# A change to a kernel

A Trainium2 kernel in Tile for eight cores. Each change is traced through the code before it is run; then its result is given, and at the end why.

## The inputs

From the reference program:

~~~python
D_MODEL = 1024
BATCH = 1
SEQ = 128
DEPTH = 1
DEC_BATCH = 1
DEC_SEQ = 1024
PAST_LEN = 128
GRID_W = 64
D_RNN = 1024
N_LRU_HEADS = 4
LRU_HEAD_DIM = D_RNN // N_LRU_HEADS
LRU_C = 8.0
CONV_W = 4
CONV_LEFT = 2
CONV_RIGHT = 1
D_FNET = 512
N_FNET_GROUPS = 8
FNET_GROUP_DIM = D_FNET // N_FNET_GROUPS
N_IN = 2 * D_RNN + D_FNET + 2 * D_MODEL
D_FF = ((8 * D_MODEL + 3 * 256 - 1) // (3 * 256)) * 256
EPS = 1e-6
kernel_name = "hybrid_rglru_fnet_diffusion_step"
_drawn_inputs = setup_float32
def setup_float32(seed: int = 0) -> dict:
    key = jax.random.key(0)
    ks = jax.random.split(key, 26)
    f32 = jnp.float32
    nrm = lambda k, s, sc: jax.random.normal(k, s, f32) * sc
    u = jax.random.uniform(ks[15], (DEPTH, 2, D_RNN), f32, minval=0.9, maxval=0.999)
    a0 = u ** (1.0 / LRU_C)
    lru_lambda = jnp.log(a0) - jnp.log1p(-a0)
    return {
        "x_prompt": nrm(ks[0], (BATCH, SEQ, D_MODEL), 1.0),
        "x_sample": nrm(ks[1], (DEC_BATCH, DEC_SEQ, D_MODEL), 1.0),
        "state_lru": nrm(ks[2], (DEC_BATCH, DEPTH, 2, D_RNN), 0.5),
        "c": nrm(ks[3], (DEC_BATCH, D_MODEL), 1.0),
        "c_ctx": nrm(ks[4], (D_MODEL,), 1.0),
        "norm1_g": 1.0 + nrm(ks[5], (DEPTH, D_MODEL), 0.02),
        "norm2_g": 1.0 + nrm(ks[6], (DEPTH, D_MODEL), 0.02),
        "ada_w": nrm(ks[7], (DEPTH, D_MODEL, 6 * D_MODEL), 0.02),
        "ada_b": nrm(ks[8], (DEPTH, 6 * D_MODEL), 0.02),
        "w_in": nrm(ks[9], (DEPTH, D_MODEL, N_IN), D_MODEL ** -0.5),
        "b_in": nrm(ks[10], (DEPTH, N_IN), 0.02),
        "conv_w": nrm(ks[11], (DEPTH, CONV_W, D_RNN), CONV_W ** -0.5),
        "conv_b": nrm(ks[12], (DEPTH, D_RNN), 0.02),
        "lru_wa": nrm(ks[13], (DEPTH, 2, N_LRU_HEADS, LRU_HEAD_DIM, LRU_HEAD_DIM), LRU_HEAD_DIM ** -0.5),
        "lru_ba": nrm(ks[14], (DEPTH, 2, D_RNN), 0.02),
        "lru_wx": nrm(ks[16], (DEPTH, 2, N_LRU_HEADS, LRU_HEAD_DIM, LRU_HEAD_DIM), LRU_HEAD_DIM ** -0.5),
        "lru_bx": nrm(ks[17], (DEPTH, 2, D_RNN), 0.02),
        "lru_lambda": lru_lambda,
        "w_lru_out": nrm(ks[18], (DEPTH, D_RNN, D_MODEL), D_RNN ** -0.5),
        "w_fnet_out": nrm(ks[19], (DEPTH, D_FNET, D_MODEL), D_FNET ** -0.5),
        "w_out": nrm(ks[20], (DEPTH, D_MODEL, D_MODEL), D_MODEL ** -0.5),
        "ffn_w_in": nrm(ks[21], (DEPTH, D_MODEL, 2 * D_FF), D_MODEL ** -0.5),
        "ffn_w_out": nrm(ks[22], (DEPTH, D_FF, D_MODEL), D_FF ** -0.5),
        "final_g": 1.0 + nrm(ks[23], (D_MODEL,), 0.02),
    }
def setup_float32(seed=0):
    import zlib
    import numpy as np
    out = dict(_drawn_inputs(seed))
    spreads = {}
    factors = {'norm1_g': 4.608, 'norm2_g': 7.801, 'lru_ba': 8.0, 'lru_bx': 7.469, 'final_g': 2.907}
    for name, (base, spread) in spreads.items():
        noise = np.random.default_rng([zlib.crc32(name.encode()), seed]).standard_normal(out[name].shape)
        drawn = base * np.exp(spread * noise) if base else spread * noise
        out[name] = __import__('jax').numpy.asarray(drawn.astype(out[name].dtype))
    for name, factor in factors.items():
        out[name] = (out[name] * factor).astype(out[name].dtype)
    return out
def setup_inputs():
    return {k: jnp.asarray(v).astype(jnp.bfloat16) for k, v in setup_float32(0).items()}
~~~

## The kernel

This version passes the check below.

~~~python
import ml_dtypes
import numpy as np
from concourse import mybir
import concourse.bass as bass
from concourse.libnrt import PhysicalAddress
from concourse.replica_groups import get_dma_mask_from_physical, logical_to_physical_core_id
AF = mybir.ActivationFunctionType
OP = mybir.AluOpType
F32 = mybir.dt.float32
BF = mybir.dt.bfloat16
GROUPS = [list(range(8))]
D = 1024
EPS = 1e-6
KB = 1024
def input_shard_spec():
    ch = ("core_a", "core_b", "hbm")
    hd = ("core_a", "core_b")
    return {
        "conv_w": (None, None, ch),
        "conv_b": (None, ch),
        "lru_wa": (None, None, hd, None, "hbm"),
        "lru_wx": (None, None, hd, None, "hbm"),
        "lru_ba": (None, None, ch),
        "lru_bx": (None, None, ch),
        "lru_lambda": (None, None, ch),
        "state_lru": (None, None, None, ch),
    }
def _constants():
    c = np.zeros((128, 9, 128), np.float64)
    n = np.arange(128)
    th = 2 * np.pi * np.outer(n, n) / 128
    c[:, 0] = np.cos(th)
    c[:, 1] = -np.sin(th)
    r, w8 = n // 8, n % 8
    th = 2 * np.pi * np.outer(r, r) / 16
    same = (w8[:, None] == w8[None, :])
    c[:, 2] = np.cos(th) * same
    c[:, 3] = -np.sin(th) * same
    d = np.arange(64)
    th = 2 * np.pi * np.outer(d, d) / 64
    co, si = np.cos(th), np.sin(th)
    for o in (0, 64):
        c[:64, 4, o:o + 64], c[64:, 4, o:o + 64] = co, si
        c[:64, 5, o:o + 64], c[64:, 5, o:o + 64] = -si, co
    for b in (0, 64):
        c[b:b + 64, 6, b:b + 64] = co
        c[b:b + 64, 7, b:b + 64] = si
    c[:, 8] = np.eye(128)
    return c.reshape(128, 1152).astype(ml_dtypes.bfloat16)
def _parity():
    m = np.zeros((8, 128, 2), np.float32)
    for r in range(8):
        o = (r % 2) * 64
        m[r, o:o + 64, 0] = (128 * 64) ** -0.5
        m[r, o:o + 64, 1] = 1.0 / 256.0
    return m
def _mask(arm, src, dst):
    base = arm.logical - arm.logical % 8
    return get_dma_mask_from_physical(*[logical_to_physical_core_id(base + r, arm.node_id_4) for r in (src, dst)])
def _target(arm, rank):
    r = arm.logical % 8
    pa = PhysicalAddress.from_phys(logical_to_physical_core_id(arm.logical - r + rank, arm.node_id_4), node_id=arm.node_id_4)
    return dict(pid=pa.pnc, routing_id=pa.rid, dma_engine_mask=_mask(arm, r, rank))
def kernel(tc, ins, outs):
    nc = tc.nc
    E = mybir.EngineType
    with tc.sbuf_pool(name="small", bufs=1) as S, tc.sbuf_pool(name="big", bufs=1) as B, \
            tc.psum_pool(name="ps", bufs=6) as PS, tc.psum_pool(name="ps2", bufs=2) as PS2, \
            nc.allow_non_contiguous_dma(reason="small strided loads"), \
            tc.manual_schedule():
        _body(tc, ins, outs, S, B, PS, PS2)
def _body(tc, ins, outs, S, B, PS, PS2):
    nc = tc.nc
    pe, act, dve, pool, sp = nc.tensor, nc.scalar, nc.vector, nc.gpsimd, nc.sync
    pid = nc.partition_id()
    half = pid % 2
    SYNC = mybir.DependencyInfo(mybir.DependencyClass.Sync, mybir.DependencyReason.DATA)
    def after(later, earlier):
        tc.add_manual_dep(later.ins, earlier.ins.name, SYNC, reason="keep the DMA queues short")
    def big(shape, dt, off, name, **kw):
        return B.tile(shape, dt, offset=off, name=name, **kw)
    def bank(shape, dt=F32):
        return PS.tile(shape, dt, name="mm")
    def sbank(shape, dt=F32):
        return PS2.tile(shape, dt, name="sm")
    WL, WO, WF, XT = 132 * KB, 148 * KB, 164 * KB, 172 * KB
    aXO = 36 * KB
    aDIR = 52 * KB
    aXR = aDIR + 27648
    aXC = aXR + 2336
    aXN = 88 * KB
    aW = aXN + 18432
    aG = aW + 9216
    aWX = aG + 9216
    aDG = aWX + 2048
    aFX = aDG + 1024
    M1 = S.tile([128, 8, 4], F32, name="M1")
    M2 = S.tile([128, 8, 8], F32, name="M2")
    xg = [big([128, 8, 2, 144], BF, aDIR + 4608 * h, "xg%d" % h) for h in range(4)]
    first = tc.collective(replica_groups=GROUPS, shared_outs=[M1[:]] + [x[:] for x in xg], sems=5)
    c = first.__enter__()
    one = S.tile([128, 1], F32, name="one")
    dve.memset(one[:], 1.0)
    brows = ins["b_in"][0].rearrange("(r p) -> r p", p=128)
    V1 = S.tile([32, 128], BF, name="V1")
    V2 = S.tile([32, 128], BF, name="V2")
    dve.memset(V1[:], 0.0)
    vrow, nrow = {}, [0, 0]
    def vload(key, src, n, w=0, eng=None):
        r = nrow[w]
        (eng or pool).dma_start(out=(V1, V2)[w][r:r + n, :], in_=src)
        vrow[key] = (w, r)
        nrow[w] += n
    warm = S.tile([128, 1], F32, name="warm")
    cc = S.tile([128, 2, 8], BF, name="cc")
    act.dma_start(out=cc[:, 0, :], in_=ins["c_ctx"].rearrange("(p k) -> p k", k=8))
    act.dma_start(out=cc[:, 1, :], in_=ins["c"][0].rearrange("(p k) -> p k", k=8))
    act.activation(warm[:], one[:], AF.Tanh)
    cst = S.tile([128, 9, 128], BF, name="cst")
    const_dram = nc.inline_tensor(_constants(), name="dft_table")
    par_dram = nc.inline_tensor(_parity(), name="parity_table")
    F128r, F128i, Ar, Ai, Bre, Bim, Dr, Di, ident = [cst[:, i, :] for i in range(9)]
    xo_s = big([128, D], BF, aXO, "xo_s")
    xo_p = big([128, D], BF, aXO + 2 * KB, "xo_p")
    dve.memset(xo_p[:], 0.0)
    xn = [big([128, 2, 144], BF, aXO + 4 * KB + 576 * h, "xn%d" % h) for h in range(4)]
    aw1 = big([128, 8, 256], BF, aXO + 7 * KB, "aw1")
    aw2 = big([128, 8, 512], BF, aDIR + 18432, "aw2")
    adar = ins["ada_w"][0].rearrange("(p k) n -> p k n", k=8)
    W = big([128, 8, 576], BF, aW, "W")
    winr = ins["w_in"][0].rearrange("(k p) n -> p k n", p=128)
    wax = big([128, 2, 2, 2, 128], BF, aWX, "wax")
    def load_w(c0, n, o):
        return sp.dma_start(out=W[:, :, o:o + n], in_=winr[:, :, bass.ds(c0, n)])
    sp.dma_start(out=xo_s[:], in_=ins["x_sample"][0, bass.ds(pid * 128, 128), :])
    sp.dma_start(out=xo_p[0:16], in_=ins["x_prompt"][0, bass.ds(pid * 16, 16), :])
    sp.dma_start(out=aw1[:], in_=adar[:, :, bass.ds(pid * 256, 256)])
    sp.dma_start(out=cst[:].rearrange("p a b -> p (a b)"), in_=const_dram[:, :])
    load_w(pid * 128, 128, 0)
    vload("g1", ins["norm1_g"][0].rearrange("(k p) -> k p", p=128), 8, eng=sp)
    vload("cw", ins["conv_w"][0], 4, eng=sp)
    vload("cb", ins["conv_b"][:, :], 1, eng=sp)
    vload("ba", ins["lru_ba"][0], 2, eng=sp)
    vload("bxg", ins["lru_bx"][0], 2, eng=sp)
    vload("lam", ins["lru_lambda"][0], 2, eng=sp)
    load_w(pid * 128 + 1024, 128, 128)
    ab = S.tile([128, 768], BF, name="ab")
    dve.memset(ab[:], 0.0)
    dve.memset(V2[:], 0.0)
    vload("st", ins["state_lru"][0, 0], 2, 1, sp)
    vload("by", brows[bass.ds(pid + 8, 1)], 1, 1, sp)
    vload("bga", brows[bass.ds(pid + 20, 1)], 1, 1, sp)
    vload("bgb", brows[bass.ds(pid + 28, 1)], 1, 1, sp)
    vload("g2", ins["norm2_g"][0].rearrange("(k p) -> k p", p=128), 8, 1, sp)
    vload("fg", ins["final_g"].rearrange("(k p) -> k p", p=128), 8, 1, sp)
    bfc = nrow[1]
    sp.dma_start(out=V2[bfc:bfc + 1, 0:64], in_=ins["b_in"][:, bass.ds(pid * 64 + 2048, 64)])
    sp.dma_start(out=ab[0:1, 256:768], in_=ins["ada_b"][:, bass.ds(pid * 512 + 2048, 512)])
    pm = S.tile([128, 2], F32, name="pm")
    sp.dma_start(out=pm[:], in_=par_dram[bass.ds(pid, 1)].rearrange("o p f -> (o p) f"))
    pool.dma_start(out=ab[0:1, 0:256], in_=ins["ada_b"][:, bass.ds(pid * 256, 256)])
    vload("bx", brows[bass.ds(pid, 1)], 1)
    ones = S.tile([1, 128], BF, name="ones")
    dve.memset(ones[:], 1.0)
    onesq = S.tile([128, 128], BF, name="onesq")
    dve.memset(onesq[:], 1.0)
    mh = S.tile([128, 1], F32, name="mh")
    dve.memset(mh[:], -0.5)
    qb = S.tile([128, 1], F32, name="qb")
    dve.memset(qb[:], 0.25)
    epst = S.tile([128, 1], F32, name="epst")
    dve.memset(epst[:], EPS)
    xr = big([128, 1158], BF, aXR, "xr")
    for o, n in ((0, 2), (130, 3), (1157, 1)):
        dve.memset(xr[:, o:o + n], 0.0)
    def rsqrt(dst, src):
        dve.tensor_scalar(dst, src, 1.0 / D, EPS, OP.mult, OP.add)
        pool.tensor_tensor(dst, dst, mh[0:dst.shape[0], 0:1].to_broadcast(list(dst.shape)), OP.pow)
    jA = big([128, 512], BF, aXO + 11 * KB, "jA")
    jD = big([128, 512], BF, aXO + 13 * KB, "jD")
    ss = S.tile([128, 4], F32, name="ss")
    rs = S.tile([128, 2], F32, name="rs")
    dve.memset(ss[:], 1.0)
    th = S.tile([128, 2, 8], F32, name="th")
    act.activation(th[:], cc[:], AF.Tanh, scale=0.5)
    cs = S.tile([128, 8, 2], BF, name="cs")
    cs32 = S.tile([128, 2, 8], F32, name="cs32")
    dve.scalar_tensor_tensor(cs32[:], th[:], 1.0, cc[:], OP.add, OP.mult)
    dve.tensor_scalar_mul(cs[:].rearrange("p k v -> p v k"), cs32[:], 0.5)
    for j, (x, m) in enumerate(((xo_s, 128), (xo_p, 16))):
        a, b = x[0:m, 0:512], x[0:m, 512:1024]
        act.activation(jA[0:m], a, AF.Square, accum_out=ss[0:m, j:j + 1])
        dve.scalar_tensor_tensor(jD[0:m], b, 1.0, b, OP.mult, OP.mult, accum_out=ss[0:m, 2 + j:3 + j])
    dve.tensor_add(ss[:, 0:2], ss[:, 0:2], ss[:, 2:4])
    rsqrt(rs[:], ss[:, 0:2])
    dgs = S.tile([128, 128], BF, name="dgs")
    dgp = S.tile([128, 16], BF, name="dgp")
    dve.tensor_scalar_mul(dgs[:], ident, rs[:, 0:1])
    dve.tensor_scalar_mul(dgp[:], ident[:, 0:16], rs[:, 1:2])
    def fill(n):
        ps = bank([128, 4, 128])
        for _ in range(n):
            pe.matmul(ps[:], onesq[:], onesq[:].unsqueeze(1).to_broadcast([128, 4, 128]), start=True, stop=True)
    fill(15)
    mod1 = S.tile([128, 4], F32, name="mod1")
    mod2 = S.tile([128, 8], F32, name="mod2")
    def ada(aw, ntn, o, mod):
        ps = sbank([128, ntn, 2])
        for nt in range(ntn):
            for kt in range(8):
                pe.matmul(ps[:, nt, :], aw[:, kt, nt * 128:(nt + 1) * 128], cs[:, kt, :], start=(kt == 0), stop=False)
            pe.matmul(ps[:, nt, :], ab[:, o + nt * 128:o + (nt + 1) * 128], onesq[:, 0:2], start=False, stop=True)
        dve.tensor_copy(mod[:], ps[:].rearrange("p a b -> p (a b)"))
    ada(aw1, 2, 0, mod1)
    for h in range(4):
        ps = bank([128, 2, 144])
        for j in range(2):
            k = h * 2 + j
            pe.matmul(ps[:, j, 16:144], xo_s[:, k * 128:(k + 1) * 128], dgs[:], start=True, stop=True)
            pe.matmul(ps[:, j, 0:16], xo_p[:, k * 128:(k + 1) * 128], dgp[:], start=True, stop=True)
        if h % 2 == 0:
            act.copy(xn[h][:], ps[:])
        else:
            dve.tensor_copy(xn[h][:], ps[:])
    VT = [S.tile([128, 32], F32, name="VT%d" % w) for w in range(2)]
    def vtrans(w):
        vps = sbank([128, 32], BF)
        pe.transpose(vps[:], (V1, V2)[w][:], ident[0:32, 0:32])
        dve.tensor_copy(VT[w][:], vps[:])
    def vcol(key, n=1, o=0):
        w, r = vrow[key]
        return VT[w][:, r + o:r + o + n]
    vtrans(0)
    fill(7)
    incs = []
    pairs = [(M1, mod1, "R p f -> S p R f")] + [(o, i, "R p k t -> S p R k t") for o, i in zip(xg, xn)]
    for k, (o, i, p) in enumerate(pairs):
        incs.append(c.remote_dma_broadcast_einops(o[:], i[:], remote_sem=c.sems[k], repeat=p))
    for k, (o, i, p) in enumerate(pairs):
        c.wait_inc(c.sems[k], incs[k], acquire=[o[:]])
    first.__exit__(None, None, None)
    bulk, chained = [], [True]
    def bulk_load(out, in_):
        i = sp.dma_start(out=out, in_=in_)
        if len(bulk) < 3:
            after(i, conv_done)
        depth = 3 if len(bulk) < 12 else 2
        if len(bulk) >= 3 and chained[0]:
            after(i, bulk[-depth])
        bulk.append(i)
        return i
    load_w(pid * 128 + 2560, 128, 256)
    diag = big([128, 4, 128], BF, aDG, "diag")
    for k in range(4):
        pool.tensor_scalar_mul(diag[:, k, :], ident, vcol("cw", 1, k))
    sq = S.tile([128, 6], F32, name="sq")
    act.activation(sq[:, 0:2], vcol("lam", 2), AF.Abs)
    act.activation(sq[:, 2:4], sq[:, 0:2], AF.Exp, scale=-1.0)
    act.activation(sq[:, 4:6], sq[:, 2:4], AF.Ln, bias=1.0)
    act.activation(warm[:], one[:], AF.Tanh)
    M1v = M1[:].rearrange("p r (n v) -> p v (r n)", v=2)
    M2v = M2[:].rearrange("p r (n v) -> p v (r n)", v=2)
    G1 = S.tile([128, 2, 8], F32, name="G1")
    sh = S.tile([128, 2, 8], F32, name="sh")
    for v in range(2):
        dve.scalar_tensor_tensor(G1[:, v, :], M1v[:, v, 8:16], 1.0, vcol("g1", 8), OP.add, OP.mult)
    modp = dve.tensor_copy(sh[:], M1v[:, :, 0:8])
    after(load_w(pid * 64 + 2048, 64, 512), modp)
    for g, nm in enumerate(("lru_wa", "lru_wx")):
        for kt, hv in ((0, half), (1, 1 - half)):
            sp.dma_start(out=wax[:, kt, :, g, :], in_=ins[nm][0, :, 0, bass.ds(hv * 128, 128)].rearrange("d k n -> k d n"))
    sp.dma_start(out=aw2[:], in_=adar[:, :, bass.ds(pid * 512 + 2048, 512)])
    xnT = big([128, 8, 1152], BF, aXN, "xnT")
    for k in range(8):
        for v, sl, dl in ((0, slice(0, 16), slice(0, 128)), (1, slice(16, 144), slice(128, 1152))):
            src = xg[k // 2][:, :, k % 2, sl]
            dst = xnT[:, k, dl].rearrange("p (r t) -> p r t", r=8)
            if k in (3, 5, 7) and v == 1:
                act.activation(dst, src, AF.Identity, scale=G1[:, v, k:k + 1], bias=sh[:, v, k:k + 1])
            else:
                dve.tensor_scalar(dst, src, G1[:, v, k:k + 1], sh[:, v, k:k + 1], OP.mult, OP.add)
    s2 = S.tile([128, 2], F32, name="s2")
    mx = S.tile([128, 2], F32, name="mx")
    dve.tensor_scalar(mx[:], vcol("lam", 2), -1.0, 0.0, OP.mult, OP.max)
    dve.tensor_add(mx[:], mx[:], sq[:, 4:6])
    dve.tensor_scalar_mul(s2[:], mx[:], -4.0)
    hb = S.tile([128, 4], F32, name="hb")
    dve.tensor_scalar_mul(hb[:], vcol("ba", 4), 0.5)
    CH = ((0, 128, 0), (128, 512, 1), (640, 512, 1))
    def zmm(t, ch):
        t0, n, v = ch
        ps = bank([128, n])
        for kt in range(8):
            pe.matmul(ps[:], W[:, kt, t * 128:(t + 1) * 128], xnT[:, kt, t0:t0 + n], start=(kt == 0), stop=(kt == 7))
        return ps
    pss = [bank([128, n]) for t0, n, v in CH]
    psy = [bank([128, n]) for t0, n, v in CH]
    def zpart(t, pp, *kts):
        for kt in kts:
            for (t0, n, v), ps in zip(CH, pp):
                pe.matmul(ps[:], W[:, kt, t * 128:(t + 1) * 128], xnT[:, kt, t0:t0 + n], start=(kt == 0), stop=(kt == 7))
    xoT = S.tile([128, 8, 144], BF, name="xoT")
    def own_t(k0, k1):
        ps = sbank([128, k1 - k0, 144])
        for k in range(k0, k1):
            pe.matmul(ps[:, k - k0, 16:144], xo_s[:, k * 128:(k + 1) * 128], ident, start=True, stop=True)
            pe.matmul(ps[:, k - k0, 0:16], xo_p[:, k * 128:(k + 1) * 128], ident[:, 0:16], start=True, stop=True)
        return ps
    for h in range(4):
        zpart(0, pss, 2 * h, 2 * h + 1)
        zpart(1, psy, h)
    for j, ((t0, n, v), ps) in enumerate(zip(CH, pss)):
        o = t0 + (2 if v == 0 else 5)
        if j == 1:
            act.activation(xr[:, o:o + n], ps[:], AF.Identity, bias=vcol("bx"))
        else:
            dve.tensor_scalar_add(xr[:, o:o + n], ps[:], vcol("bx"))
    xo = big([128, 1152], BF, aXC, "xc_own")
    xp = big([128, 1152], BF, aXC + 2304, "xc_partner")
    for j, (t0, n, v) in enumerate(CH):
        o = t0 + (0 if v == 0 else 3)
        ps = bank([128, n])
        for k in range(4):
            pe.matmul(ps[:], diag[:, k, :], xr[:, o + k:o + k + n], start=(k == 0), stop=(k == 3))
        if j == 1:
            act.activation(xo[:, t0:t0 + n], ps[:], AF.Identity, bias=vcol("cb"))
        else:
            conv_done = dve.tensor_scalar_add(xo[:, t0:t0 + n], ps[:], vcol("cb"))
    with tc.collective(replica_groups=GROUPS, shared_outs=[xp[:]], sems=1, stream="pair") as c:
        for arm in tc.SwitchCoreId([mybir.EngineType.Pool]):
            t = _target(arm, (arm.logical % 8) ^ 1)
            assert t["dma_engine_mask"].bit_count() == 16
            c.remote_dma(xp[:], xo[:], remote_sem=c.sems[0], **t)
        c.wait_inc(c.sems[0], 16, acquire=[xp[:]])
    wl = big([128, 8, D], BF, WL, "wl")
    wo = big([128, 8, D], BF, WO, "wo")
    wf = big([128, 4, D], BF, WF, "wf")
    wfr = ins["w_fnet_out"][0].rearrange("(k p) n -> p k n", p=128)
    wlr = ins["w_lru_out"][0].rearrange("(k p) n -> p k n", p=128)
    wor = ins["w_out"][0].rearrange("(k p) n -> p k n", p=128)
    after(load_w(pid * 128 + 3584, 128, 384), conv_done)
    for t, r, n in ((wf, wfr, 4), (wl, wlr, 8), (wo, wor, 8)):
        for k in range(0, n, 2):
            bulk_load(t[:, k:k + 2, :], r[:, k:k + 2, :])
    ffr = ins["ffn_w_in"][0].rearrange("(k p) (u n) -> p k u n", p=128, u=2)
    fin = []
    NG = (3, 3, 3, 3, 3, 3, 2, 2)
    G0 = (0, 3, 6, 9, 12, 15, 18, 20)
    def load_fin(g):
        w = NG[g] * 128
        t = big([128, 8, 2, w], BF, G0[g] * 4 * KB, "fin%d" % g)
        for u in range(2):
            for k in (0, 4):
                n = 4
                bulk_load(t[:, k:k + n, u, :], ffr[:, k:k + n, u, G0[g] * 128:G0[g] * 128 + w])
        fin.append(t)
    for g in range(3):
        load_fin(g)
    gy = big([128, 8, 144], BF, aG, "gy")
    gat = big([128, 8, 144], BF, aG + 2304, "gat")
    gbt = big([128, 8, 144], BF, aG + 4608, "gbt")
    ft = big([128, 8, 144], BF, aG + 6912, "ft")
    def split(tl, ch):
        t0, n, v = ch
        if v == 0:
            return tl[:, :, 0:16]
        s = (t0 - 128) // 128
        return tl[:, s:s + n // 128, 16:144]
    def tok(ap, ch):
        return ap.rearrange("p (s t) -> p s t", t=16 if ch[2] == 0 else 128)
    zpart(1, psy, 4, 5)
    vtrans(1)
    zpart(1, psy, 6, 7)
    zbh = S.tile([128, 2], F32, name="zbh")
    dve.tensor_scalar_mul(zbh[:], vcol("bga", 2), 0.5)
    yx = big([128, 1152], F32, aXO + 4 * KB, "yx")
    yw = big([128, 1152], F32, aXO + 9 * KB, "yw")
    for (t0, n, v), ps in zip(CH, psy):
        dve.tensor_scalar_add(yx[:, t0:t0 + n], ps[:], vcol("by"))
    A_, GI, Q_, MU = [], [], [], []
    for d in range(2):
        o = aDIR + d * 13824
        A_.append(big([128, 1152], F32, o, "A%d" % d))
        Q_.append(big([128, 1152], F32, o + 4608, "Q%d" % d))
        GI.append(big([128, 1152], BF, o + 9216, "GI%d" % d))
        MU.append(big([128, 1152], BF, o + 11520, "MU%d" % d))
    def lru_tanh(d):
        for ch in CH:
            t0, n, v = ch
            sl = slice(t0, t0 + n)
            for g in range(2):
                ps = bank([128, n])
                for kt, src in ((0, xo), (1, xp)):
                    pe.matmul(ps[:], wax[:, kt, d, g, :], src[:, sl], start=(kt == 0), stop=(kt == 1))
                dst = A_[d] if g == 0 else GI[d]
                act.activation(dst[:, sl], ps[:], AF.Tanh, scale=0.5, bias=hb[:, 2 * g + d:2 * g + d + 1])
    def lru_act(d):
        act.activation(A_[d][:], A_[d][:], AF.Exp, scale=s2[:, d:d + 1], bias=s2[:, d:d + 1])
    def lru_in(d):
        dve.scalar_tensor_tensor(GI[d][:], GI[d][:], 1.0, xo[:], OP.add, OP.mult)
    def lru_q(d):
        dve.tensor_mul(Q_[d][:], A_[d][:], A_[d][:])
    xfT = big([64, 1152], BF, aFX, "xfT")
    def fproj(ch):
        t0, n, v = ch
        ps = bank([64, n])
        for kt in range(8):
            pe.matmul(ps[:], W[:, kt, 512:576], xnT[:, kt, t0:t0 + n], start=(kt == 0), stop=(kt == 7))
        dve.tensor_scalar_add(xfT[:, t0:t0 + n], ps[:], VT[1][0:64, bfc:bfc + 1])
    for k0, k1 in ((0, 3), (3, 6), (6, 8)):
        dve.tensor_copy(xoT[:, k0:k1, :], own_t(k0, k1)[:])
    fproj(CH[0])
    dve.tensor_mul(yw[:], yx[:], yx[:])
    dve.tensor_scalar(yw[:], yw[:], 0.044715, 1.0, OP.mult, OP.add)
    dve.tensor_mul(yw[:], yw[:], yx[:])
    pool.tensor_scalar_mul(yx[:], yx[:], 0.5)
    lru_tanh(0)
    ada(aw2, 4, 256, mod2)
    with tc.collective(replica_groups=GROUPS, shared_outs=[M2[:]], sems=1) as c:
        inc = c.remote_dma_broadcast_einops(M2[:], mod2[:], remote_sem=c.sems[0], repeat="R p f -> S p R f")
        c.wait_inc(c.sems[0], inc, acquire=[M2[:]])
    lru_act(0)
    lru_in(0)
    lru_q(0)
    lru_tanh(1)
    lru_act(1)
    xfs = big([128, 8, 64], BF, XT, "xfs")
    VTs = big([128, 16, 8, 8], BF, XT + KB, "VTs")
    U = big([128, 8, 2, 128], BF, XT + 3 * KB, "U")
    xfp = S.tile([128, 64], BF, name="xfp")
    VTp = S.tile([128, 128], BF, name="VTp")
    fproj(CH[1])
    lru_q(1)
    fproj(CH[2])
    ps_a1 = zmm(2, CH[1])
    def scan(d):
        dve.tensor_mul(GI[d][:], MU[d][:], GI[d][:])
        for sl, h0 in ((slice(0, 128), 0.0), (slice(128, 1152), vcol("st", 1, d))):
            a, b = A_[d][:, sl], GI[d][:, sl]
            if d == 1:
                a, b = a[:, ::-1], b[:, ::-1]
            dve.tensor_tensor_scan(b, a, b, h0, OP.mult, OP.add)
    def gate(t, tl, ch, ps):
        act.activation(split(tl, ch), tok(ps[:], ch), AF.Tanh, scale=0.5, bias=zbh[:, t - 2:t - 1])
    psx = sbank([128, 9, 64], BF)
    pe.transpose(psx[:, 8, :], xfT[:, 0:128], ident[0:64, 0:64])
    for j in range(8):
        pe.transpose(psx[:, j, :], xfT[:, 128 + j:1152:8], ident[0:64, 0:64])
    act.activation(MU[0][:], Q_[0][:], AF.Sqrt, scale=-0.25, bias=qb[:])
    act.activation(MU[1][:], Q_[1][:], AF.Sqrt, scale=-0.25, bias=qb[:])
    ps_a0 = zmm(2, CH[0])
    ps_a2 = zmm(2, CH[2])
    scan(0)
    lru_in(1)
    act.activation(yw[:], yw[:], AF.Tanh, scale=0.7978845608028654)
    act.copy(xfs[:], psx[:, 0:8, :])
    act.copy(xfp[:], psx[:, 8, :])
    gate(2, gat, CH[1], ps_a1)
    gate(2, gat, CH[0], ps_a0)
    yb = big([128, 1152], BF, aXO + 14 * KB - 512, "yb")
    pool.tensor_mul(yw[:], yw[:], yx[:])
    pool.tensor_add(yb[:], yw[:], yx[:])
    psv = sbank([128, 128])
    pe.matmul(psv[0:64, :], xfp[:], F128r, start=True, stop=True)
    pe.matmul(psv[64:128, :], xfp[:], F128i, start=True, stop=True)
    for h in range(2):
        ps = bank([128, 4, 128])
        for k in range(4):
            pe.matmul(ps[0:64, k, :], xfs[:, h * 4 + k, :], Ar, start=True, stop=True)
            pe.matmul(ps[64:128, k, :], xfs[:, h * 4 + k, :], Ai, start=True, stop=True)
        act.copy(VTs[:, :, :, h * 4:h * 4 + 4].rearrange("p r w j -> p j r w"),
                 ps[:].rearrange("p j (r w) -> p j r w", w=8))
    act.copy(VTp[:], psv[:])
    gate(2, gat, CH[2], ps_a2)
    gate(3, gbt, CH[0], zmm(3, CH[0]))
    B2 = cst[:, 4:6, :].rearrange("p a b -> p (a b)")
    for h in range(4):
        ps = bank([128, 2, 2, 128])
        for k in range(2):
            q = h * 2 + k
            pe.matmul(ps[:, k].rearrange("p a b -> p (a b)"),
                      VTs[:, 2 * q:2 * q + 2, :, :].rearrange("p r w j -> p (r w j)"), B2, start=True, stop=True)
        act.copy(U[:, h * 2:h * 2 + 2], ps[:])
    psp = sbank([128, 128])
    pe.matmul(psp[:], Bre, VTp[:], start=True, stop=True)
    act.activation(ft[:, :, 0:16], psp[:].rearrange("p (s t) -> p s t", t=16), AF.Copy, scale=pm[:, 0:1])
    gate(3, gbt, CH[1], zmm(3, CH[1]))
    scan(1)
    st_out = S.tile([128, 2], BF, name="st_out")
    dve.tensor_copy(st_out[:, 0:1], GI[0][:, 127:128])
    dve.tensor_copy(st_out[:, 1:2], GI[1][:, 0:1])
    dve.tensor_add(GI[0][:], GI[0][:], GI[1][:])
    dve.tensor_mul(gy[:, :, 0:16], yb[:, 0:128].rearrange("p (s t) -> p s t", t=16),
                   GI[0][:, 0:128].rearrange("p (s t) -> p s t", t=16))
    dve.tensor_mul(gy[:, :, 16:144], yb[:, 128:1152].rearrange("p (s t) -> p s t", t=128),
                   GI[0][:, 128:1152].rearrange("p (s t) -> p s t", t=128))
    for h in range(2):
        ps = bank([128, 4, 128])
        for k in range(4):
            q = h * 4 + k
            pe.matmul(ps[:, k, :], U[:, q, 0, :], Dr, start=True, stop=False)
            pe.matmul(ps[:, k, :], U[:, q, 1, :], Di, start=False, stop=True)
        if h:
            dve.tensor_scalar_mul(ft[:, h * 4:h * 4 + 4, 16:144], ps[:], pm[:, 1:2])
        else:
            act.activation(ft[:, h * 4:h * 4 + 4, 16:144], ps[:], AF.Copy, scale=pm[:, 1:2])
    gate(3, gbt, CH[2], zmm(3, CH[2]))
    act.activation(warm[:], one[:], AF.Sqrt)
    mr = S.tile([128, 8, 144], BF, name="mr")
    gar = S.tile([128, 8, 144], BF, name="gar")
    gbr = S.tile([128, 8, 144], BF, name="gbr")
    fr = S.tile([128, 8, 144], BF, name="fr")
    str_ = S.tile([128, 8, 2], BF, name="str_")
    order = ((gar, gat), (mr, gy), (fr, ft), (gbr, gbt))
    with tc.collective(replica_groups=GROUPS, shared_outs=[o[:] for o, i in order] + [str_[:]], sems=5) as c:
        incs = []
        for k, (o, i) in enumerate(order):
            incs.append(c.remote_dma_broadcast_einops(o[:], i[:], remote_sem=c.sems[k], rearrange="R p S t -> S p R t"))
        last = c.last_trigger
        incs.append(c.remote_dma_broadcast_einops(str_[:], st_out[:], remote_sem=c.sems[4], repeat="R p f -> S p R f"))
        for k, (o, i) in enumerate(order):
            c.wait_inc(c.sems[k], incs[k], acquire=[o[:]])
        c.wait_inc(c.sems[4], incs[4], acquire=[str_[:]])
    chained[0] = False
    for g in range(3, 8):
        load_fin(g)
        if g == 3:
            after(bulk[-4], last)
    fout = big([128, 22, D], BF, 88 * KB, "fout")
    for q in range(2):
        for k0 in range(0, 22, 4):
            k1 = min(k0 + 4, 22)
            bulk_load(fout[:, k0:k1, q * 512:(q + 1) * 512],
                      ins["ffn_w_out"][0, k0 * 128:k1 * 128, q * 512:(q + 1) * 512].rearrange("(k p) n -> p k n", p=128))
    EX = S.tile([128, 4, 8, 144], BF, name="EX")
    tmp2 = S.tile([128, 2, 8], F32, name="tmp2")
    for v in range(2):
        pool.tensor_scalar_add(tmp2[:, v, :], M2v[:, v, 16:24], 1.0)
        pool.tensor_mul(tmp2[:, v, :], tmp2[:, v, :], vcol("g2", 8))
    for e in range(4):
        for v, sl in ((0, slice(0, 16)), (1, slice(16, 144))):
            src = tmp2[:, v, :] if e == 2 else M2v[:, v, e * 8:(e + 1) * 8]
            n = sl.stop - sl.start
            pool.tensor_copy(EX[:, e, :, sl], src.unsqueeze(2).to_broadcast([128, 8, n]))
    gate1, shift2, scale2, gate2 = [EX[:, e] for e in range(4)]
    mb = big([128, 8, 144], BF, XT, "mb")
    mixin = big([128, 8, 144], BF, XT + 2304, "mixin")
    frp = big([128, 4, 144], BF, XT + 4608, "frp")
    G3 = ((0, 3), (3, 6), (6, 8))
    def colmm(lhs_fn, rhs_fn, nk, n0, n1, width=144):
        ps = bank([128, n1 - n0, width])
        for nt in range(n0, n1):
            for k in range(nk):
                pe.matmul(ps[:, nt - n0, :], lhs_fn(k, nt), rhs_fn(k), start=(k == 0), stop=(k == nk - 1))
        return ps
    def colmm_k(lhs_fn, rhs_fn, nk, groups, width=144):
        pss = [bank([128, n1 - n0, width]) for f, n0, n1 in groups]
        for k in range(nk):
            for (f, n0, n1), ps in zip(groups, pss):
                for nt in range(n0, n1):
                    pe.matmul(ps[:, nt - n0, :], lhs_fn(f, k, nt), rhs_fn(k), start=(k == 0 and nt == n0), stop=(k == nk - 1 and nt == n1 - 1))
        return pss
    pas = [colmm(lambda k, nt: wl[:, k, nt * 128:(nt + 1) * 128], lambda k: mr[:, k, :], 8, n0, n1) for n0, n1 in G3]
    fr2 = fr[:].rearrange("p (k two) t -> p k two t", two=2)
    dve.tensor_add(frp[:], fr2[:, :, 0, :], fr2[:, :, 1, :])
    for (n0, n1), pa in zip(G3, pas):
        dve.scalar_tensor_tensor(mixin[:, n0:n1, :], gar[:, n0:n1, :], 1.0, pa[:], OP.add, OP.mult)
    for n0, n1 in G3:
        pb = colmm(lambda k, nt: wf[:, k, nt * 128:(nt + 1) * 128], lambda k: frp[:, k, :], 4, n0, n1)
        dve.scalar_tensor_tensor(mb[:, n0:n1, :], gbr[:, n0:n1, :], 1.0, pb[:], OP.add, OP.mult)
        dve.tensor_add(mixin[:, n0:n1, :], mixin[:, n0:n1, :], mb[:, n0:n1, :])
    x1 = big([128, 8, 144], F32, WL, "x1")
    h2 = big([128, 8, 144], BF, WL + 4608, "h2")
    x1s = big([128, 8, 144], BF, WL + 13248, "x1s")
    xs = big([128, 8, 144], BF, XT, "xs")
    T1 = 80
    parts = ((0, T1), (T1, 144))
    R1 = S.tile([128, 144], F32, name="R1")
    def wo_mm(h, n0):
        c0, c1 = parts[h]
        return colmm_k(lambda f, k, nt: wo[:, k, nt * 128:(nt + 1) * 128], lambda k: mixin[:, k, c0:c1], 8,
                       ((0, n0, n0 + 4),), c1 - c0)[0]
    def x1_part(h, n0, ps):
        c0, c1 = parts[h]
        ns = slice(n0, n0 + 4)
        dve.scalar_tensor_tensor(x1[:, ns, c0:c1], ps[:], 0.5, gate1[:, ns, c0:c1], OP.mult, OP.mult)
        dve.tensor_add(x1[:, ns, c0:c1], x1[:, ns, c0:c1], xoT[:, ns, c0:c1])
        act.activation(x1s[:, ns, c0:c1], x1[:, ns, c0:c1], AF.Square)
    def sumsq(h):
        c0, c1 = parts[h]
        ps = sbank([128, c1 - c0])
        for k in range(8):
            pe.matmul(ps[:], onesq[:], x1s[:, k, c0:c1], start=(k == 0), stop=(k == 7))
        act.activation(R1[:, c0:c1], ps[:], AF.Sqrt, scale=1.0 / D, bias=epst[:])
    def xs_part(h, n0):
        c0, c1 = parts[h]
        ns = slice(n0, n0 + 4)
        dve.tensor_mul(xs[:, ns, c0:c1], x1[:, ns, c0:c1], scale2[:, ns, c0:c1])
    def h2_part(h):
        c0, c1 = parts[h]
        dve.reciprocal(R1[:, c0:c1], R1[:, c0:c1])
        for k0 in (0, 2, 4, 6):
            ks = slice(k0, k0 + 2)
            dve.tensor_mul(h2[:, ks, c0:c1], xs[:, ks, c0:c1], R1[:, c0:c1].unsqueeze(1).to_broadcast([128, 2, c1 - c0]))
            dve.tensor_add(h2[:, ks, c0:c1], h2[:, ks, c0:c1], shift2[:, ks, c0:c1])
    x1_part(0, 0, wo_mm(0, 0))
    x1_part(0, 4, wo_mm(0, 4))
    wb0, wb1 = wo_mm(1, 0), wo_mm(1, 4)
    xs_part(0, 0)
    xs_part(0, 4)
    sumsq(0)
    x1_part(1, 0, wb0)
    h2_part(0)
    x1_part(1, 4, wb1)
    fill(8)
    actt = big([128, 22, 144], BF, WL + 6912, "actt")
    ya = [[big([T1, 8, 512], BF, WO + 8 * KB * q, "ya0%d" % q) for q in range(2)]]
    def ffn(g, c0, c1, both):
        w = NG[g]
        lf = lambda u, k, nt: fin[g][:, k, u, nt * 128:(nt + 1) * 128]
        rf = lambda k: h2[:, k, c0:c1]
        if both:
            pu, pv = colmm_k(lf, rf, 8, ((0, 0, w), (1, 0, w)), c1 - c0)
        else:
            pu, = colmm_k(lf, rf, 8, ((0, 0, w),), c1 - c0)
            pv, = colmm_k(lf, rf, 8, ((1, 0, w),), c1 - c0)
        return w, pu, pv
    def swiglu(g, c0, c1, w, pu, pv):
        su = big([128, 3, 144], BF, WF + 4608, "su", bufs=2)
        act.activation(su[:, 0:w, c0:c1], pu[:], AF.Silu)
        dve.tensor_mul(actt[:, G0[g]:G0[g] + w, c0:c1], su[:, 0:w, c0:c1], pv[:])
    f0 = ffn(0, 0, T1, True)
    sumsq(1)
    act.activation(warm[:], one[:], AF.Silu)
    f1 = ffn(1, 0, T1, False)
    xs_part(1, 0)
    xs_part(1, 4)
    h2_part(1)
    swiglu(0, 0, T1, *f0)
    swiglu(1, 0, T1, *f1)
    for g in range(2):
        swiglu(g, T1, 144, *ffn(g, T1, 144, g == 0))
    for y in ya[0]:
        pool.memset(y[:], 0.0)
    for g in range(2, 8):
        swiglu(g, 0, 144, *ffn(g, 0, 144, False))
        if g == 3:
            dfg = big([128, 8, 128], BF, 14 * KB, "dfg")
            for k in range(8):
                pool.tensor_scalar_mul(dfg[:, k, :], ident, vcol("fg", 1, k))
            ya.append([big([144 - T1, 8, 512], BF, (24 + 8 * q) * KB, "ya1%d" % q) for q in range(2)])
            for y in ya[1]:
                pool.memset(y[:], 0.0)
    act.activation(warm[:], one[:], AF.Sqrt)
    ps = sbank([16, 128], BF)
    sto = S.tile([128, 2, 8], BF, name="sto")
    pool.tensor_copy(sto[:], str_[:].rearrange("p r d -> p d r"))
    pe.transpose(ps[:], sto[:].rearrange("p d r -> p (d r)"), ident)
    stt = S.tile([16, 128], BF, name="stt")
    dve.tensor_copy(stt[:], ps[:])
    sp.dma_start(out=outs[2][0, 0].rearrange("d (r p) -> (d r) p", p=128), in_=stt[:])
    x2 = big([128, 8, 144], F32, 0, "x2")
    x2s = big([128, 8, 144], BF, 4608, "x2s")
    x2b = big([128, 8, 144], BF, 6912, "x2b")
    ys = [[big([c1 - c0, 512], BF, 9216 + (2 * h + q) * KB, "ys%d%d" % (h, q)) for q in range(2)]
          for h, (c0, c1) in enumerate(parts)]
    def project(h, n0, n1):
        c0, c1 = parts[h]
        return colmm_k(lambda f, k, nt: fout[:, k, nt * 128:(nt + 1) * 128], lambda k: actt[:, k, c0:c1], 22,
                       ((0, n0, n1),), c1 - c0)[0]
    def residual(h, n0, n1, ps):
        c0, c1 = parts[h]
        ns = slice(n0, n1)
        if h == 0:
            dve.tensor_mul(x2[:, ns, c0:c1], ps[:], gate2[:, ns, c0:c1])
            dve.tensor_add(x2b[:, ns, c0:c1], x2[:, ns, c0:c1], x1[:, ns, c0:c1])
        else:
            for k in range(n0, n1):
                dve.scalar_tensor_tensor(x2b[:, k, c0:c1], ps[:, k - n0, :], M2v[:, 1, 24 + k:25 + k], x1[:, k, c0:c1],
                                         OP.mult, OP.add)
        act.activation(x2s[:, ns, c0:c1], x2b[:, ns, c0:c1], AF.Square)
    def finish_part(h):
        c0, c1 = parts[h]
        m = c1 - c0
        pt = [bank([m, 4, 128]) for _ in range(2)]
        pr = sbank([m, 1])
        for k in range(8):
            pe.matmul(pr[:], x2s[:, k, c0:c1], onesq[:, 0:1], start=(k == 0), stop=(k == 7))
        R2 = S.tile([128, 1], F32, name="R2", bufs=2)
        act.activation(R2[0:m], pr[:], AF.Sqrt, scale=1.0 / D, bias=epst[0:m])
        dve.reciprocal(R2[0:m], R2[0:m])
        for k in range(8):
            pe.matmul(pt[k // 4][:, k % 4, :], x2b[:, k, c0:c1], dfg[:, k, :], start=True, stop=True)
        act.activation(ys[h][0][:].rearrange("p (a b) -> p a b", b=128), pt[0][:], AF.Copy, scale=R2[0:m])
        dve.tensor_scalar_mul(ys[h][1][:].rearrange("p (a b) -> p a b", b=128), pt[1][:], R2[0:m])
        for arm in tc.SwitchCoreId([mybir.EngineType.Pool]):
            r = arm.logical % 8
            n = sum(_mask(arm, k, 0).bit_count() for k in range(8))
            for q in range(2):
                c.remote_dma(ya[h][q][:, r], ys[h][q][:], remote_sem=c.sems[2 * h + q], **_target(arm, 0))
            if r == 0:
                for q in range(2):
                    c.wait_inc(c.sems[2 * h + q], n, acquire=[ya[h][q][:]])
    outr = outs[1][0].rearrange("(r t) (q d) -> q t r d", t=128, q=2)
    outp = outs[0][0].rearrange("(r t) (q d) -> q t r d", t=16, q=2)
    with tc.collective(replica_groups=GROUPS, shared_outs=[y[:] for z in ya for y in z], sems=4, stream="tail") as c:
        residual(0, 0, 4, project(0, 0, 4))
        residual(0, 4, 8, project(0, 4, 8))
        ps = project(1, 0, 2)
        finish_part(0)
        residual(1, 0, 2, ps)
        for q in range(2):
            sp.dma_start(out=outr[q, 0:T1 - 16], in_=ya[0][q][16:T1])
            sp.dma_start(out=outp[q], in_=ya[0][q][0:16])
        for n0, n1 in ((2, 4), (4, 6), (6, 7), (7, 8)):
            residual(1, n0, n1, project(1, n0, n1))
        finish_part(1)
        for q in range(2):
            sp.dma_start(out=outr[q, T1 - 16:128], in_=ya[1][q][:])
~~~

## The check

Each version is built for the chip and then run in the instruction-level simulator with its race detector on. The run must end, and the outputs must be finite and agree with the reference within bounds. A version can fail by a data race, a semaphore race, a deadlock, NaN or inf, wrong values, a read of memory that it has not written, or a refusal by the build. The simulator fills memory that was never written with NaN and refuses most reads of bytes that still belong to an earlier tile. Tile gives a tile its slot at its first write; tiles of one tag take their slots in the order in which the code first writes them, while other ready work may be reordered; a deadlock over slots is found when the kernel is built. The race detector takes semaphore waits and drains, with what follows from them, as order. Queue order serves between TensorE's matmuls and transposes, except in the row-tile case below; on another engine it does not order a compute instruction's write after an earlier compute instruction's read, whatever the distance. It also counts as data races, when nothing orders them, two engines on one PSUM bank and 32-partition quadrant, reads included; two matmuls from different row tiles of one tiling mode into one bank and quadrant; and two Pool instructions in which different Q7 cores both read or both write the same 16 partitions, the cores being counted from each operand's start partition. A wait on an engine's compute instruction covers its earlier compute instructions. Most reads of SBUF or PSUM bytes last written under another tensor's name are refused, padding included.

## Change 1, to the kernel above

~~~diff
--- before.py
+++ after.py
@@ -94,10 +94,13 @@
     aWX = aG + 9216
     aDG = aWX + 2048
     aFX = aDG + 1024
-    M1 = S.tile([128, 8, 4], F32, name="M1")
     M2 = S.tile([128, 8, 8], F32, name="M2")
-    xg = [big([128, 8, 2, 144], BF, aDIR + 4608 * h, "xg%d" % h) for h in range(4)]
-    first = tc.collective(replica_groups=GROUPS, shared_outs=[M1[:]] + [x[:] for x in xg], sems=5)
+    U16 = mybir.dt.uint16
+    XK = ((0, 1), (1, 2), (2, 4), (4, 6), (6, 8))
+    XS = [(k1 - k0) * 144 + 8 * (k0 == 0) for k0, k1 in XK]
+    xg = [big([128, 8, XS[i]], BF if i else U16, aDIR + 16 * sum(XS[:i]), "xg%d" % i) for i in range(5)]
+    M1 = xg[0][:, :, 144:152].bitcast(F32)
+    first = tc.collective(replica_groups=GROUPS, shared_outs=[x[:] for x in xg], sems=5)
     c = first.__enter__()
     one = S.tile([128, 1], F32, name="one")
     dve.memset(one[:], 1.0)
@@ -123,9 +126,9 @@
     xo_s = big([128, D], BF, aXO, "xo_s")
     xo_p = big([128, D], BF, aXO + 2 * KB, "xo_p")
     dve.memset(xo_p[:], 0.0)
-    xn = [big([128, 2, 144], BF, aXO + 4 * KB + 576 * h, "xn%d" % h) for h in range(4)]
+    xn = [big([128, XS[i]], BF if i else U16, aXO + 4 * KB + 2 * sum(XS[:i]) + 16 * (i > 0), "xn%d" % i) for i in range(5)]
     aw1 = big([128, 8, 256], BF, aXO + 7 * KB, "aw1")
-    aw2 = big([128, 8, 512], BF, aDIR + 18432, "aw2")
+    aw2 = big([128, 8, 512], BF, aDIR + 18560, "aw2")
     adar = ins["ada_w"][0].rearrange("(p k) n -> p k n", k=8)
     W = big([128, 8, 576], BF, aW, "W")
     winr = ins["w_in"][0].rearrange("(k p) n -> p k n", p=128)
@@ -202,7 +205,7 @@
         for _ in range(n):
             pe.matmul(ps[:], onesq[:], onesq[:].unsqueeze(1).to_broadcast([128, 4, 128]), start=True, stop=True)
     fill(15)
-    mod1 = S.tile([128, 4], F32, name="mod1")
+    mod1 = xn[0][:, 144:152].bitcast(F32)
     mod2 = S.tile([128, 8], F32, name="mod2")
     def ada(aw, ntn, o, mod):
         ps = sbank([128, ntn, 2])
@@ -210,7 +213,7 @@
             for kt in range(8):
                 pe.matmul(ps[:, nt, :], aw[:, kt, nt * 128:(nt + 1) * 128], cs[:, kt, :], start=(kt == 0), stop=False)
             pe.matmul(ps[:, nt, :], ab[:, o + nt * 128:o + (nt + 1) * 128], onesq[:, 0:2], start=False, stop=True)
-        dve.tensor_copy(mod[:], ps[:].rearrange("p a b -> p (a b)"))
+        dve.tensor_copy(mod, ps[:].rearrange("p a b -> p (a b)"))
     ada(aw1, 2, 0, mod1)
     for h in range(4):
         ps = bank([128, 2, 144])
@@ -218,10 +221,11 @@
             k = h * 2 + j
             pe.matmul(ps[:, j, 16:144], xo_s[:, k * 128:(k + 1) * 128], dgs[:], start=True, stop=True)
             pe.matmul(ps[:, j, 0:16], xo_p[:, k * 128:(k + 1) * 128], dgp[:], start=True, stop=True)
-        if h % 2 == 0:
-            act.copy(xn[h][:], ps[:])
+        if h == 0:
+            act.copy(xn[0][:, 0:144].bitcast(BF), ps[:, 0, :])
+            act.copy(xn[1][:], ps[:, 1, :])
         else:
-            dve.tensor_copy(xn[h][:], ps[:])
+            (dve.tensor_copy if h % 2 else act.copy)(xn[h + 1][:], ps[:].rearrange("p j t -> p (j t)"))
     VT = [S.tile([128, 32], F32, name="VT%d" % w) for w in range(2)]
     def vtrans(w):
         vps = sbank([128, 32], BF)
@@ -233,10 +237,9 @@
     vtrans(0)
     fill(7)
     incs = []
-    pairs = [(M1, mod1, "R p f -> S p R f")] + [(o, i, "R p k t -> S p R k t") for o, i in zip(xg, xn)]
-    for k, (o, i, p) in enumerate(pairs):
-        incs.append(c.remote_dma_broadcast_einops(o[:], i[:], remote_sem=c.sems[k], repeat=p))
-    for k, (o, i, p) in enumerate(pairs):
+    for k, (o, i) in enumerate(zip(xg, xn)):
+        incs.append(c.remote_dma_broadcast_einops(o[:], i[:], remote_sem=c.sems[k], repeat="R p f -> S p R f"))
+    for k, o in enumerate(xg):
         c.wait_inc(c.sems[k], incs[k], acquire=[o[:]])
     first.__exit__(None, None, None)
     bulk, chained = [], [True]
@@ -258,13 +261,14 @@
     act.activation(sq[:, 2:4], sq[:, 0:2], AF.Exp, scale=-1.0)
     act.activation(sq[:, 4:6], sq[:, 2:4], AF.Ln, bias=1.0)
     act.activation(warm[:], one[:], AF.Tanh)
-    M1v = M1[:].rearrange("p r (n v) -> p v (r n)", v=2)
+    M1v = M1.rearrange("p r (n v) -> p v r n", v=2)
     M2v = M2[:].rearrange("p r (n v) -> p v (r n)", v=2)
     G1 = S.tile([128, 2, 8], F32, name="G1")
     sh = S.tile([128, 2, 8], F32, name="sh")
     for v in range(2):
-        dve.scalar_tensor_tensor(G1[:, v, :], M1v[:, v, 8:16], 1.0, vcol("g1", 8), OP.add, OP.mult)
-    modp = dve.tensor_copy(sh[:], M1v[:, :, 0:8])
+        dve.scalar_tensor_tensor(G1[:, v, :].rearrange("p (r n) -> p r n", n=2), M1v[:, v, 4:8, :], 1.0,
+                                 vcol("g1", 8).rearrange("p (r n) -> p r n", n=2), OP.add, OP.mult)
+    modp = dve.tensor_copy(sh[:].rearrange("p v (r n) -> p v r n", n=2), M1v[:, :, 0:4, :])
     after(load_w(pid * 64 + 2048, 64, 512), modp)
     for g, nm in enumerate(("lru_wa", "lru_wx")):
         for kt, hv in ((0, half), (1, 1 - half)):
@@ -273,7 +277,10 @@
     xnT = big([128, 8, 1152], BF, aXN, "xnT")
     for k in range(8):
         for v, sl, dl in ((0, slice(0, 16), slice(0, 128)), (1, slice(16, 144), slice(128, 1152))):
-            src = xg[k // 2][:, :, k % 2, sl]
+            i = [i for i, (k0, k1) in enumerate(XK) if k0 <= k < k1][0]
+            o = (k - XK[i][0]) * 144
+            src = xg[i][:, :, o + sl.start:o + sl.stop]
+            src = src if i else src.bitcast(BF)
             dst = xnT[:, k, dl].rearrange("p (r t) -> p r t", r=8)
             if k in (3, 5, 7) and v == 1:
                 act.activation(dst, src, AF.Identity, scale=G1[:, v, k:k + 1], bias=sh[:, v, k:k + 1])
@@ -407,15 +414,16 @@
         for kt in range(8):
             pe.matmul(ps[:], W[:, kt, 512:576], xnT[:, kt, t0:t0 + n], start=(kt == 0), stop=(kt == 7))
         dve.tensor_scalar_add(xfT[:, t0:t0 + n], ps[:], VT[1][0:64, bfc:bfc + 1])
-    for k0, k1 in ((0, 3), (3, 6), (6, 8)):
-        dve.tensor_copy(xoT[:, k0:k1, :], own_t(k0, k1)[:])
+    for k0, k1 in ((0, 3), (3, 6)):
+        act.copy(xoT[:, k0:k1, :], own_t(k0, k1)[:])
     fproj(CH[0])
+    act.copy(xoT[:, 6:8, :], own_t(6, 8)[:])
     dve.tensor_mul(yw[:], yx[:], yx[:])
     dve.tensor_scalar(yw[:], yw[:], 0.044715, 1.0, OP.mult, OP.add)
     dve.tensor_mul(yw[:], yw[:], yx[:])
     pool.tensor_scalar_mul(yx[:], yx[:], 0.5)
     lru_tanh(0)
-    ada(aw2, 4, 256, mod2)
+    ada(aw2, 4, 256, mod2[:])
     with tc.collective(replica_groups=GROUPS, shared_outs=[M2[:]], sems=1) as c:
         inc = c.remote_dma_broadcast_einops(M2[:], mod2[:], remote_sem=c.sems[0], repeat="R p f -> S p R f")
         c.wait_inc(c.sems[0], inc, acquire=[M2[:]])
~~~

### Trace

1. The diff, hunk by hunk.
 - M1 leaves pool `S`. `xg` becomes five tiles in `B`, the first of dtype uint16, and M1 becomes a float32 view of columns 144:152 of `xg[0]`. The collective keeps `sems=5`.
 - `xn` becomes five tiles with new offsets, and `aw2` moves from aDIR+18432 to aDIR+18560.
 - `mod1` becomes a float32 view of `xn[0]`, and `ada` writes `mod` directly.
 - The h loop copies bank halves into `xn[0]` and `xn[1]`, and whole banks into `xn[2..4]`.
 - The broadcast loop uses one pattern for all five pairs, on semaphores 0 to 4.
 - `M1v`, `G1` and `sh` become four-dimensional views, and the xnT source index is recomputed.
 - The `xoT` copies move from VectorE to ScalarE, the third one after `fproj(CH[0])`. `mod2[:]` is passed to `ada`.

2. Sizes. `XS = [(k1 - k0) * 144 + 8 * (k0 == 0) ...]` gives 152, 144, 288, 288, 288, with sum 1160. One `xg[i]` holds 8·XS 2-byte elements, so 16·XS bytes: 2432, 2304, 4608, 4608, 4608. Its offset `16 * sum(XS[:i])` is 0, 2432, 4736, 9344, 13952, and the end is 18560. The tiles abut without overlap, and each offset is a multiple of 32. `aw2` starts at 18560 with 8192 bytes and ends at 26752, below aXR at aDIR+27648. This closes.

3. `xn` in bytes from aXO: `xn[0]` is 4096 to 4400, padded to 4416. `xn[1]` starts at 4096+304+16 = 4416, `xn[2]` at 4704, `xn[3]` at 5280, `xn[4]` at 5856 with end 6432. `aw1` starts at 7168. The 16 extra bytes are exactly the padding of the first tile, so no neighbour lies in another's padding.

4. Do the float32 views fall on legal addresses? Column 144 is byte 288, and the rows of `xg[0]` step 304 bytes, both multiples of 4. Eight 2-byte elements become four floats, so M1 is [128,8,4] with a row step of 76 floats, and `mod1` is [128,4], the shape of `"p a b -> p (a b)"` over [128,2,2]. The Trainium skill's SBUF page asks that an operand start at a multiple of its element size, and these do. This is legal.

5. Who writes each byte of `xn[0]` before its broadcast? Bytes 288:304 come from `dve.tensor_copy(mod, ...)`. Bytes 0:288 come from `act.copy(xn[0][:, 0:144].bitcast(BF), ps[:, 0, :])`. Both go through views of the same tile, and the broadcast reads all 152 columns. Tile tracks both writers as accesses to `xn[0]`, so the send waits for VectorE and ScalarE. The two writes touch disjoint bytes, so nothing is needed between them. How `bitcast` keeps the tile's identity is not printed; the call is on a slice of the tile itself.

6. The h loop. h=0: both reads of the bank are on ScalarE, shape [128,144] each, into `xn[0]` and `xn[1]`. h=1: `dve.tensor_copy` into `xn[2]`, [128,288] from `"p j t -> p (j t)"`, holding k=2,3. h=2: `act.copy` into `xn[3]`, k=4,5. h=3: VectorE into `xn[4]`, k=6,7. Each bank has one reading engine, so no bank is shared between two readers, and the banks' writer is ordered by Tile.

7. Broadcast. `zip(xg, xn)` gives five pairs; input [128,XS] and output [128,8,XS] fit "R p f -> S p R f", the pattern M1 used. Dtypes match per pair, uint16 with uint16 and bfloat16 with bfloat16, so no cast arises. Semaphore k gets one broadcast and one wait `c.wait_inc(c.sems[k], incs[k], acquire=[o[:]])`. Five semaphores, five users, none shared: no other increment can meet a wait.

8. Modulation indices. Old `M1v[:, v, 8:16]` ran over (r n) with n=2, so index 8 is r=4, n=0 and 15 is r=7, n=1. New `M1v[:, v, 4:8, :]` is r 4..7, n 0..1, the same order. `G1[:, v, :]` and `vcol("g1", 8)` are split as (r n) with n=2, so all three operands are [128,4,2]. For `sh`, source and destination are both [128,2,4,2]: a partition dim and three free dims, within the 4-D tensor layout that the SBUF page describes. The v step of 1, r step of 76 and n step of 2 all stay inside a partition's row. The values agree with the old ones.

9. xnT source. k=0: i=0, o=0, `xg[0][:, :, 0:16]` and `16:144`, viewed as BF; columns 144:152 are never taken as data. k=1: i=1, o=0. k=3: i=2, o=144, columns 144:160 and 160:288. k=7: i=4, o=144. All are in range and shaped [128,8,16] or [128,8,128], matching `dst`. The comprehension's own `i` does not leak.

10. Does M1's new home die too early? Its readers are `G1` and `sh` only; every later modulation reads M2. `A_[0]` at aDIR first overwrites `xg[0]` in `lru_tanh(0)`, and Tile makes that write wait for the recorded readers. `Q_[1]` covers 18432 to 23040, which now includes the last 128 bytes of `xg[4]` as well as `aw2`. Its write in `lru_q(1)` follows the xnT reads and `ada(aw2, ...)` and fills the whole tile before the scan phase reads it. `yx` over `xn` and `aw1` keeps its full write before reading; the senders' release of `xn` is Tile's, with the semantics unprinted.

11. The moved `xoT` copies and the two "sm" slots. After `vtrans(1)`, `own_t(0,3)` and `own_t(3,6)` take slots, each 3·144·4 = 1728 bytes, under one bank. TensorE then runs `fproj(CH[0])` and `own_t(6,8)`, the latter needing the first ScalarE copy gone. Does ScalarE reach that copy? Its previous work is the conv activation at j=1, already needed by `xo`; the tanhs of `lru_tanh(0)` come after the third copy. So ScalarE runs copy, copy, copy, tanh, while TensorE runs own, own, fproj, own, gate matmuls. `fproj(CH[0])` needs an "mm" bank, and the conv banks are freed by the earlier `xo` writes; `psy` is freed by the `yx` adds, which need `psy`, `vcol("by")`, written by `vtrans(1)` earlier, and the release of `xn` and `aw1`, whose bytes `yx` takes and whose readers come earlier. No wait points backward, so there is no cycle. `ada(aw2)` then takes the next slot behind the second copy.

12. Operands there: ScalarE reads float32 PSUM and writes bfloat16 SBUF, both allowed. `xoT` is read much later by VectorE in `x1_part`, a cross-engine dependency that Tile supplies. No other use of `M1[:]` or `mod1[:]` remains, so no indexing on a vanished tile.

13. Weighing. Layout, indices, semaphores, slot order and lifetimes all close. The riskiest new access is the uint16 `xn[0]`/`xg[0]` pair carrying float32 and bfloat16 views; it closes on `mod1 = xn[0][:, 144:152].bitcast(F32)`, a 4-byte-aligned slice of the very tile that is sent. The residual doubt is how the builder treats a bitcast view as a first write. The forecast is a pass.

Verdict before the run: it passes the check (chance of passing: 82 in 100).

### Result

The version passed the check.

## Why change 1 passed

A near version produced NaN or inf:

~~~text
concourse.bass_interp.WorkerFailure: Worker process crashed during simulation: 5 (exit code 1), 8 (exit code 1)
Worker 5 raised bass_rust.NonfiniteError: xn0_138 has 2 nan elements, 0.010279605263157894%
(The other workers' errors are in this exception's `raised`, and on stderr.)
~~~

From that version to this one:

~~~diff
--- before.py
+++ after.py
@@ -96,7 +96,8 @@
     aFX = aDG + 1024
     M2 = S.tile([128, 8, 8], F32, name="M2")
+    U16 = mybir.dt.uint16
     XK = ((0, 1), (1, 2), (2, 4), (4, 6), (6, 8))
     XS = [(k1 - k0) * 144 + 8 * (k0 == 0) for k0, k1 in XK]
-    xg = [big([128, 8, XS[i]], BF, aDIR + 16 * sum(XS[:i]), "xg%d" % i) for i in range(5)]
+    xg = [big([128, 8, XS[i]], BF if i else U16, aDIR + 16 * sum(XS[:i]), "xg%d" % i) for i in range(5)]
     M1 = xg[0][:, :, 144:152].bitcast(F32)
     first = tc.collective(replica_groups=GROUPS, shared_outs=[x[:] for x in xg], sems=5)
@@ -126,5 +127,5 @@
     xo_p = big([128, D], BF, aXO + 2 * KB, "xo_p")
     dve.memset(xo_p[:], 0.0)
-    xn = [big([128, XS[i]], BF, aXO + 4 * KB + 2 * sum(XS[:i]) + 16 * (i > 0), "xn%d" % i) for i in range(5)]
+    xn = [big([128, XS[i]], BF if i else U16, aXO + 4 * KB + 2 * sum(XS[:i]) + 16 * (i > 0), "xn%d" % i) for i in range(5)]
     aw1 = big([128, 8, 256], BF, aXO + 7 * KB, "aw1")
     aw2 = big([128, 8, 512], BF, aDIR + 18560, "aw2")
@@ -222,5 +223,5 @@
             pe.matmul(ps[:, j, 0:16], xo_p[:, k * 128:(k + 1) * 128], dgp[:], start=True, stop=True)
         if h == 0:
-            act.copy(xn[0][:, 0:144], ps[:, 0, :])
+            act.copy(xn[0][:, 0:144].bitcast(BF), ps[:, 0, :])
             act.copy(xn[1][:], ps[:, 1, :])
         else:
@@ -280,4 +281,5 @@
             o = (k - XK[i][0]) * 144
             src = xg[i][:, :, o + sl.start:o + sl.stop]
+            src = src if i else src.bitcast(BF)
             dst = xnT[:, k, dl].rearrange("p (r t) -> p r t", r=8)
             if k in (3, 5, 7) and v == 1:
~~~

`xn[0]` carries bfloat16 activations in columns 0:144 and raw float32 bits of `mod1` in columns 144:152. It could most easily break on the tile's dtype: a float32's low 16 bits are arbitrary mantissa bits, and read as bfloat16 some have an all-ones exponent and a non-zero mantissa, which is NaN. `BF if i else U16` gives the carrier an integer type that has no NaN. The lines `act.copy(xn[0][:, 0:144].bitcast(BF), ps[:, 0, :])` and `src if i else src.bitcast(BF)` restore the numeric type where values are meant, so the activations are not converted to integers.

The near version declared both carriers `BF`. Its message, `xn0_138 has 2 nan elements, 0.010279605263157894%`, fits: 128·152 = 19456 elements, and 2/19456 is that percentage. The differing lines change only dtypes and views, and the repaired version, which writes the same bytes, ends with finite outputs. So the activations and the `mod1` floats are finite; the high half of a finite float32 is never a bfloat16 NaN, which leaves low halves of `mod1` floats as the two elements. The message does not say which instruction triggered the check.

The deciding rule, that an operand is judged in the dtype of the view through which it is read (the declared dtype where, as in the broadcast's `i[:]`, the read takes no bitcast), is not stated by the message but fits the two runs: the message counts `xn0` in two-byte elements, and the same bytes declared uint16 raise nothing. In the kernel before the change, `mod1` and `M1` were separate float32 tiles, which protected them. The near version on a chip: not run.

The trace in hindsight. Right outcome, but the real risk was only touched. Step 13 named the uint16 pair as the riskiest access, yet closed it on "a 4-byte-aligned slice of the very tile that is sent"; alignment and tile identity hold equally in the near version that failed. Step 7 noted matching dtypes and "no cast", but no step asked how float32 bits look in a bfloat16 tile. One detail of step 1 is wrong: `G1` is written through a three-dimensional view, [128,4,2] as step 8 has it, and only `M1v` and the view of `sh` have four dimensions. Nothing rests on it. The offsets of steps 2 and 3, the indices of steps 8 and 9 and the slot order of step 11 recount as written. The open doubts of steps 5 and 13 (bitcast views as writes) and step 10 (release of `xn`) are settled for the build and simulator only.

To carry over. When float32 data is packed into a narrower tile through `bitcast`, check what its halves mean in the dtype of each view through which they are read (the declared dtype where the read takes no bitcast), since the finite check can see NaN there; an integer carrier avoids that if every numeric write and read views its own dtype.
